# A change to a kernel

A Trainium2 kernel in raw Bass. Each change is traced through the code before it is run; then its result is given, and at the end why.

## The inputs

From the reference program:

~~~python
D_MODEL = 1024
BATCH = 1
SEQ = 256
DEPTH = 1
HEAD_DIM = 64
N_Q_HEADS = D_MODEL // HEAD_DIM
N_KV_HEADS = N_Q_HEADS // 4
Q_PER_KV = N_Q_HEADS // N_KV_HEADS
ATTN_WIDTH = N_Q_HEADS * HEAD_DIM
KV_WIDTH = N_KV_HEADS * HEAD_DIM
WINDOW = 128
ATTN_BLOCK = 128
ROPE_THETA = 10000.0
CONV_WIDTH = D_MODEL
CONV_KERNEL = 3
N_BRANCH = 2
IN_WIDTH = ATTN_WIDTH + 2 * KV_WIDTH + 3 * CONV_WIDTH + N_BRANCH * D_MODEL
N_EXPERTS = 32
TOP_K = 4
D_FF = D_MODEL
SWIGLU_LIMIT = 7.0
SWIGLU_ALPHA = 1.702
MOE_BLOCK = 128
RMS_EPS = 1e-5
kernel_name = "hybrid_swa_shortconv_moe_block"
_drawn_inputs = setup_inputs
def setup_inputs(seed: int = 0) -> dict:
    key = jax.random.key(seed)
    ks = jax.random.split(key, 20)
    f32 = jnp.float32
    nrm = lambda k, shape, s: jax.random.normal(k, shape, f32) * s
    L = DEPTH
    return {
        "x": nrm(ks[0], (BATCH, SEQ, D_MODEL), 1.0),
        "g_mix": 1.0 + nrm(ks[1], (L, D_MODEL), 0.02),
        "w_in": nrm(ks[2], (L, D_MODEL, IN_WIDTH), D_MODEL ** -0.5),
        "b_in": nrm(ks[3], (L, IN_WIDTH), 0.02),
        "sinks": nrm(ks[4], (L, N_Q_HEADS), 0.5),
        "w_conv": nrm(ks[5], (L, CONV_KERNEL, CONV_WIDTH), CONV_KERNEL ** -0.5),
        "w_attn_o": nrm(ks[6], (L, ATTN_WIDTH, D_MODEL), ATTN_WIDTH ** -0.5),
        "w_conv_o": nrm(ks[7], (L, CONV_WIDTH, D_MODEL), CONV_WIDTH ** -0.5),
        "w_out": nrm(ks[8], (L, D_MODEL, D_MODEL), D_MODEL ** -0.5),
        "g_ffn": 1.0 + nrm(ks[9], (L, D_MODEL), 0.02),
        "w_router": nrm(ks[10], (L, D_MODEL, N_EXPERTS), D_MODEL ** -0.5),
        "b_router": nrm(ks[11], (L, N_EXPERTS), 0.01),
        "w_gate": nrm(ks[12], (L, N_EXPERTS, D_MODEL, D_FF), D_MODEL ** -0.5),
        "b_gate": nrm(ks[13], (L, N_EXPERTS, D_FF), 0.02),
        "w_up": nrm(ks[14], (L, N_EXPERTS, D_MODEL, D_FF), D_MODEL ** -0.5),
        "b_up": nrm(ks[15], (L, N_EXPERTS, D_FF), 0.02),
        "w_down": nrm(ks[16], (L, N_EXPERTS, D_FF, D_MODEL), D_FF ** -0.5),
        "b_down": nrm(ks[17], (L, N_EXPERTS, D_MODEL), 0.02),
        "g_final": 1.0 + nrm(ks[18], (D_MODEL,), 0.02),
    }
def setup_inputs(seed=0):
    import zlib
    import numpy as np
    out = dict(_drawn_inputs(seed))
    spreads = {}
    factors = {'sinks': 4.911, 'b_gate': 6.776, 'b_up': 8.0, 'b_down': 6.53, 'g_final': 2.902}
    for name, (base, spread) in spreads.items():
        noise = np.random.default_rng([zlib.crc32(name.encode()), seed]).standard_normal(out[name].shape)
        drawn = base * np.exp(spread * noise) if base else spread * noise
        out[name] = __import__('jax').numpy.asarray(drawn.astype(out[name].dtype))
    for name, factor in factors.items():
        out[name] = (out[name] * factor).astype(out[name].dtype)
    return out
~~~

## The kernel

This version passes the check below. Parts that the changes do not touch are left out, as marked.

~~~python
from contextlib import ExitStack
import concourse.bass as bass
import numpy as np
from concourse import mybir
F32 = mybir.dt.float32
F32R = mybir.dt.float32r
BF16 = mybir.dt.bfloat16
I32 = mybir.dt.int32
U32 = mybir.dt.uint32
ALU = mybir.AluOpType
ACT = mybir.ActivationFunctionType
AX = mybir.AxisListType
P = 128
D = 1024
KB = D // P
T = 256
TT = T // P
HD = 64
NQ = D // HD
NKV = NQ // 4
NE = 32
TOPK = 4
EPS = 1e-5
# ... lines 24 to 30 left out
PW = 256
BQ = D // 4
NIN = 6 * NKV + 2
NP1 = NIN + 12
RING1 = 3
RUN = 4
RUNS = KB // RUN
RING = 40 // RUN
AREAS = RUN // 2
PHYS = [5, 2, 9, 3, 4, 1, 0, 6, 7, 8]
# ... lines 41 to 53 stand in the diff
C_ID, C_COL, C_FIRST = 0, 128, 136
C_TRI, C_ONE = 136, 264
C_IOTA, C_UP = 392, 456
C_SPENT = 520
C_SEL, C_M0, C_M1 = 520, 552, 680
C_COS, C_SIN = 936, 1192
C_W = C_SPENT + D
def shape_constants():
# ... lines 62 to 70 left out
    half = HD // 2
    inv = np.float32(10000.0) ** (-np.arange(half, dtype=np.float32) / np.float32(half))
    ang = np.arange(T, dtype=np.float32)[None, :] * inv[p % half][:, None]
    c[:, C_COS:C_COS + T] = np.cos(ang)
    c[:, C_SIN:C_SIN + T] = np.sin(ang) * np.where(p % HD < half, -1.0, 1.0)[:, None]
# ... lines 76 to 80 left out
class Steps:
    def __init__(self, eng, sem):
        self.eng, self.sem, self.n, self.base = eng, sem, 0, 0
# ... lines 84 to 87 left out
    def begin_loop(self, i, per_turn):
        self.at, self.per_turn, self.before = self.n, per_turn, self.base
        self.base = self.before + i * per_turn
    def end_loop(self, turns):
        assert self.n - self.at == self.per_turn, (self.n - self.at, self.per_turn)
        self.base = self.before
        self.n = self.at + self.per_turn * turns
def hybrid_block(nc, A, out):
    ctx = ExitStack()
    with ctx:
        def sb(name, shape, dt=F32):
            return ctx.enter_context(nc.sbuf_tensor(name, shape, dt))
        def sem(name):
            return ctx.enter_context(nc.semaphore(name))
        ring_at = -(-nc.sbuf_base // 32) * 32
        ring = sb("ring", [P, RING, RUN * D])
        cst = sb("cst", [P, C_W])
        xres = sb("xres", [P, TT, D])
        gbc = sb("gbc", [P, D])
        wr = sb("wr", [P, KB, NE])
        bias3 = sb("bias3", [3 * NE, 2, D], BF16)
        pick = sb("pick", [3 * NE, NE], BF16)
        chosen = sb("chosen", [3 * NE, CW], BF16)
# ... lines 111 to 118 stand in the diff
        small = sb("small", [P, 64])
        tri16 = sb("tri16", [P, 2 * P], BF16)
        pos = sb("pos", [P, TT, NE + 1])
        wgt = sb("wgt", [P, TT, NE + 1])
        Mf = sb("Mf", [P, TT, NE])
        Mb = sb("Mb", [P, TT, NE], BF16)
        cnt = sb("cnt", [P, NE])
        novt = sb("novt", [P, 1], I32)
        psum = ctx.enter_context(nc.psum_tensor("psum", [P, 8, 512], F32))
        def slot(s):
            return ring[:, s // AREAS, (s % AREAS) * KB * PW:(s % AREAS + 1) * KB * PW]
        def parts(name, at, shape):
            return nc.alloc_sbuf_tensor_at(name, shape, F32R, offset=at)
        def at_slot(s):
            return ring_at + s * KB * PW * 4
        normed_at, mt_at = at_slot(16), at_slot(17)
        normed = nc.alloc_sbuf_tensor_at("normed", [P, TT, D], F32, offset=normed_at)
        mt = nc.alloc_sbuf_tensor_at("mt", [P, KB, T], F32, offset=mt_at)
        hh = parts("hh", at_slot(4), [P, 2, KB, T])
        hH, hL = hh[:, 0], hh[:, 1]
# ... lines 139 to 141 left out
        wH, wL = w2[:, :, 0], w2[:, :, 1]
        mH, mL = parts("mH", mt_at, [P, KB, T]), parts("mL", normed_at, [P, KB, T])
        ga = mt
        gc = normed.rearrange("p t (k c) -> p (t k) c", c=T)
        kz = slot(3).rearrange("p (g h t) -> p g h t", g=NKV, h=2)
# ... lines 147 to 174 left out
        bias = work[:, 0:2 * BQ].rearrange("p (m c) -> p m c", m=2)
        bcut = nc.alloc_sbuf_tensor_at("bcut", [P, 3, 2, BQ], BF16, offset=work_at + 4 * 512)
        ysb = work[:, 3584:4096]
        ysq = work[:, 1024:3072].rearrange("p (b n) -> p b n", b=2 * TT)
        guarded = sb("guarded", [P, TT, TOPK + NE])
        lg = guarded[:, :, TOPK:TOPK + NE]
        less4 = work[:, 4840:4840 + TT * (TOPK + NE)].rearrange("p (t e) -> p t e", t=TT)
        top8 = work[:, 4976:4992].rearrange("p (t k) -> p t k", t=TT)
        below = work[:, 4912:4976].rearrange("p (t e) -> p t e", t=TT)
        tops = work[:, 4992:4994]
        more = work[:, 4608:4608 + NK * NE]
        bv = ph1[:, 2688:2688 + PW]
        wT = sb("wT", [NE, T])
        Gr = work[:, 4712:4840].rearrange("p (t c) -> p t c", t=TT)
        Mr0 = work[:, 4994:4996]
        posT = work[0:NE, 4096:4096 + T]
        ovF = work[0:NE, 4360:4360 + NK]
        ovn, ovo = work[0:NE, 4372:4373], work[0:NE, 4373:4374]
        ovE, ovK, ovR = (work[0:NE, 4380 + n * NJ:4380 + (n + 1) * NJ] for n in range(3))
        posO = work[:, 4608:4608 + TT * NJ].rearrange("p (t j) -> p t j", t=TT)
        wgtO = work[:, 4608 + 2 * NJ:4608 + 4 * NJ].rearrange("p (t j) -> p t j", t=TT)
        eid = sb("eid", [1, NJ], I32)
        ident, tri, ones = cst[:, C_ID:C_ID + P], cst[:, C_TRI:C_TRI + P], cst[:, C_ONE:C_ONE + P]
        iota = cst[:, C_IOTA:C_IOTA + CW]
        count_up = cst[:, C_UP:C_UP + CW]
        g1T, bT, wcT, g2T = parT[:, 0:8], parT[:, 8:60], parT[:, 60:84], parT[:, 84:92]
        piece_full = [sem(f"piece_full{s}") for s in range(RING1)]
        slot_full = [sem(f"slot_full{s}") for s in range(RING)]
# ... lines 203 to 209 stand in the diff
        bias_in, bias_cut, bias_rest, bias_out = sem("bias_in"), sem("bias_cut"), sem("bias_rest"), sem("bias_out")
        dve_step, act_step, pool_step = sem("dve_step"), sem("act_step"), sem("pool_step")
        ssq_ready, ms_ready, rstd_ready, normed_ready = (sem("ssq_ready"), sem("ms_ready"), sem("rstd_ready"),
                                                         sem("normed_ready"))
        par_turned, par_ready, x_turned, hT_ready = sem("par_turned"), sem("par_ready"), sem("x_turned"), sem("hT_ready")
# ... lines 215 to 217 left out
        wH_ready, first_high = sem("wH_ready"), sem("first_high")
        wL0_ready, wL1_ready = sem("wL0_ready"), sem("wL1_ready")
        hH_ready, zH_ready, zL_ready, aH_ready = sem("hH_ready"), sem("zH_ready"), sem("zL_ready"), sem("aH_ready")
# ... lines 221 to 245 left out
        gfin_in, x2g_ready, out_done = sem("gfin_in"), sem("x2g_ready"), sem("out_done")
        out_ready = [[sem(f"out_ready{t}{h}") for h in range(2)] for t in range(TT)]
        def pieces(w):
            return w.rearrange("(k p) n -> p k n", p=P)
        w_in, w_ao, w_co, w_o = (pieces(A[n][0]) for n in ("w_in", "w_attn_o", "w_conv_o", "w_out"))
        experts = [A[n].rearrange("l e (p h r) n -> (l e) p h r n", p=P, r=RUN) for n in ("w_gate", "w_up")]
        experts.append(A["w_down"].rearrange("l e (h p r) n -> (l e) p h r n", p=P, r=RUN))
        KCOL, VCOL = D // PW, D // PW + 1
        first = (D + 512) // PW
        CB, CC, CX, GA, GC = (first + 4 * n for n in range(5))
        body_cols = [0, CC, CX, CB, GA, GC]
        def phys(r):
            return PHYS[r]
# ... lines 259 to 264 stand in the diff
            def load1(s, src):
# ... lines 266 to 272 stand in the diff
            sp.dma_start(bv, A["b_in"][0:1, VCOL * PW:(VCOL + 1) * PW].partition_broadcast(P)).then_inc(small_in, 16)
            sp.dma_start(snk[:, :], A["sinks"][0:1, :].partition_broadcast(P)).then_inc(small_in, 16)
            sp.dma_start(wr[:, :, :], A["w_router"][0].rearrange("(k p) e -> p k e", p=P)).then_inc(small_in, 16)
            sp.dma_start(brt[:, :], A["b_router"][0:1, :].partition_broadcast(P)).then_inc(small_in, 16)
            sp.dma_start(g2k[:, :], A["g_ffn"][0].rearrange("(p k) -> p k", k=KB)).then_inc(small_in, 16)
# ... lines 278 to 281 left out
            def load_halves(e, p, r, wait):
# ... lines 283 to 286 left out
                for h, (a, b, full) in enumerate(cuts):
                    wait(h)
                    sp.dma_start(ring[:, s, a * D:b * D], src[:, :, a:b, :].rearrange("a p r n -> p (a r n)")).then_inc(full, 16)
            def slot_split(n):
                sp.wait_ge(wL0_ready, n + (1 - RING1))
                sp.wait_ge(wL1_ready, n + (1 - RING1))
            ahead = [(0, 1), (0, 2), (0, 3), (0, 4), (0, 5), (1, 0)]
            with sp.Fori(0, NKV - 1) as i:
                for at, (later, c) in enumerate(ahead):
                    slot_split(i * 6 + (3 + at))
                    load1((3 + at) % RING1, w_in[:, :, bass.ds(i * PW + (body_cols[c] + later) * PW, PW)])
            def place_bias(part):
# ... lines 299 to 302 left out
                for quarter in range(4):
                    sp.dma_start(bias3[(2 - part) * NE:(3 - part) * NE, :, quarter * BQ:(quarter + 1) * BQ],
                                 bcut[quarter:P:4, part, :, :]).then_inc(bias_out, 16)
# ... lines 306 to 309 left out
            for nth, src in enumerate(tail):
# ... lines 311 to 318 left out
                if nth == 3:
                    sp.dma_start(gbc[:, :], A["g_final"].rearrange("(a d) -> a d", a=1).partition_broadcast(P)).then_inc(gfin_in, 16)
                if nth == 8:
                    sp.wait_ge(pT_turned, NKV)
                    for m, name in enumerate(("b_gate", "b_up")):
                        sp.dma_start(bias[:, m, :], A[name][0].rearrange("e (q c) -> (e q) c", c=BQ)).then_inc(bias_in, 16)
                    sp.wait_ge(rotated, NKV + 1)
                    sp.wait_ge(max_ready, NKV)
                    sp.dma_start(bdn, A["b_down"][0]).then_inc(bdn_in, 16)
# ... lines 328 to 344 left out
            def expert_turn(it, first):
                for c in range(UNROLL):
                    def wait(r, s):
# ... lines 348 to 356 left out
                        if not (first and p < RING):
                            sp.wait_ge(weights_used, it * (UNROLL * EP) + (p + 1 - RING))
                        else:
                            for area in range(s * AREAS, (s + 1) * AREAS):
                                if area < RING1:
                                    slot_split(max(n for n in range(NP1) if n % RING1 == area) + RING1)
                                elif area == RING1:
# ... lines 364 to 367 left out
                    load_expert(it * UNROLL + c, c, wait)
            expert_turn(0, True)
            with sp.Fori(1, NE // UNROLL) as it:
                expert_turn(it, False)
            a, b = NE - 2, NE - 1
            pair = [(e, r) for e in (a, b) for r in range(2 * RUNS)] + [(e, r) for e in (a, b) for r in range(2 * RUNS, EP)]
            for nth, (e, r) in enumerate(pair):
# ... lines 375 to 382 left out
            with sp.If(nov > 0):
                sp.wait_ge(ov_dve, 3)
                with sp.Fori(0, nov) as j:
# ... lines 386 to 398 stand in the diff
                return psum[:, b, lo:lo + n]
            def project_T(b, n, par, src, between=None):
                high, low = src
                for m in range(2):
                    if m and between is not None:
                        between()
                    pe.wait_ge(wH_ready, n * 2 + (m + 1))
                    for k in range(KB):
                        for x in (low, high):
                            pe.matmul(bank(b, m * T, T), wH[:, par, m, k, :], x[:, k, :], start=(k == 0 and x is low),
                                      stop=False)
                    pe.wait_ge((wL0_ready, wL1_ready)[m], n + 1)
                    for k in range(KB):
                        mm = pe.matmul(bank(b, m * T, T), wL[:, par, m, k, :], high[:, k, :], start=False, stop=(k == KB - 1))
                    mm.then_inc(blocks_done, 1)
            def project_both(b, n, par, both, between=None):
                for m in range(2):
                    if m and between is not None:
                        between()
                    pe.wait_ge(wH_ready, n * 2 + (m + 1))
                    for k in range(KB):
                        pe.matmul(bank(b[m]).rearrange("p (x t) -> p x t", x=2), wH[:, par, m, k, :], both[:, :, k, :],
                                  start=(k == 0), stop=(k == KB - 1))
                    pe.wait_ge((wL0_ready, wL1_ready)[m], n + 1)
                    for k in range(KB):
                        mm = pe.matmul(bank(b[m], 0, T), wL[:, par, m, k, :], both[:, 0, k, :], start=False, stop=(k == KB - 1),
                                       skip_group_check=True)
                    mm.then_inc(blocks_done, 1)
            def project(b, n, par, src, between=None, late=None, by_rows=None):
                high, low = src
                pe.wait_ge(wH_ready, n * 2 + 2)
                def block(t, ks, within=None):
                    for k, x, w in [(k, x, wH) for k in ks for x in (low, high)] + [(k, high, wL) for k in ks]:
                        if w is wL and k == ks[0]:
                            if t == 0:
                                pe.wait_ge(wL0_ready, n + 1)
                                pe.wait_ge(wL1_ready, n + 1)
                            if within is not None:
                                within()
                        mm = pe.matmul(bank(b[t], t * PW, PW).rearrange("p (m n) -> p m n", m=2),
                                       x[:, k, t * P:(t + 1) * P], w[:, par, :, k, :],
                                       start=(k == 0 and x is low), stop=(k == KB - 1 and w is wL))
# ... lines 441 to 451 left out
                    if t and between is not None:
                        between()
                    mm = block(t, range(KB) if late is None else range(KB - 2, KB))
# ... lines 455 to 472 stand in the diff
                    pe.wait_ge((wL0_ready, wL1_ready)[m], 1)
                    for k in range(KB):
                        mm = pe.matmul(bank(banks[m], 0, T), wL[:, 0, m, k, :], high[:, k, :], start=False, stop=(k == KB - 1))
                    mm.then_inc(blocks_done, 1)
            pe.wait_ge(kz_ready, 1)
# ... lines 478 to 489 stand in the diff
            with pe.Fori(0, NKV) as i:
                project_both(Q_BANKS, i * 6 + 2, 0, hh)
                project_both(C_BANKS, i * 6 + 3, 1, hh, lambda: pe.wait_ge(bank6_read, i + 1))
                def scores():
                    pe.wait_ge(rotated, i + 2)
                    pe.wait_ge(kcur_ready, i + 1)
                    for m in range(2):
                        for h in range(2):
                            a = slice(64 * h, 64 * h + 64)
                            pe.matmul(bank((3, 7)[h], m * P, P), q[a, m, 0:P], kcur[a, 0:P], start=True, stop=True,
                                      tile_position=(64 * h, 0))
                    for m in range(2):
                        for h in range(2):
                            a = slice(64 * h, 64 * h + 64)
                            mm = pe.matmul(bank(4 + h, m * T, T), q[a, m, P:2 * P], kcur[a, :], start=True,
                                           stop=True, tile_position=(64 * h, 0))
                    mm.then_inc(scores_ready, 1)
                project_T(1, i * 6 + 4, 0, (hH, hL), scores)
                pe.wait_ge(raw_ready, i + 2)
                project_T(2, i * 6 + 5, 1, (hH, hL))
                pe.wait_ge(cc_ready, i + 1)
                project_T(0, i * 6 + 6, 0, (hH, hL))
                pe.wait_ge(p_ready, i + 1)
                for h in range(4):
                    pe.transpose(bank(3, h * P, P), sm[:, h * P:(h + 1) * P], ident)
                for n in range(8):
                    tr = pe.transpose(bank(4 + n // 4, (n % 4) * P, P), sm[:, 512 + n * P:512 + (n + 1) * P], ident)
                tr.then_inc(pT_turned, 1)
# ... lines 518 to 548 left out
            def turn_rows(i, t):
                for k in range(2):
                    at = i * PW + k * P
                    tr = pe.transpose(bank(3 + i % 3, k * T + t * P, P), xres[:, t, at:at + P], ident)
                return tr
            def turn_x1(i):
                pe.wait_ge(x1_ready, i + 1)
                for t in range(TT):
                    tr = turn_rows(i, t)
                tr.then_inc(x1_turned, 1)
# ... lines 559 to 601 left out
            pe.matmul(bank(7, 128, NE), one16, Mb[:, 1, :], start=False, stop=True).then_inc(ranks_ready, 1)
# ... lines 603 to 610 left out
            def turn_xe(nth):
                pe.wait_ge(rows_ready, nth + 1)
                for r in range(RUN):
                    tr = pe.transpose(bank(6, r * P, P), rows.rearrange("p (i r) -> p i r", r=RUN)[:, :, r], ident)
                tr.then_inc(xe_turned, 1)
            def turn_first():
                for half, came in enumerate((rows_half, rows_ready)):
                    pe.wait_ge(came, 1)
                    for r in range(2 * half, 2 * half + 2):
                        tr = pe.transpose(bank(5 + half, r * P, P), rows.rearrange("p (i r) -> p i r", r=RUN)[:, :, r], ident)
                    tr.then_inc((first_turned, xe_turned)[half], 1)
# ... lines 622 to 662 left out
            def turn_weights(j):
                pe.wait_ge(Gw_ready, j + 1)
                for t in range(TT):
                    tr = pe.transpose(bank(4, t * P, P), Gw[:, t, :, :].rearrange("p h c -> p (h c)"), ident)
                tr.then_inc(S_turned, 1)
            def turn_act(j):
                pe.wait_ge(act_ready, j + 1)
                for b in range(4):
                    tr = pe.transpose(bank(5, b * P, P), act_runs[:, b // RUN, :, b % RUN], ident)
                tr.then_inc(act_turned, 1)
            def turn_wgt():
                pe.wait_ge(wgt_ready, 1)
                for t in range(TT):
                    tr = pe.transpose(bank(6, t * P, P)[0:NE], wgt[:, t, 0:NE], ident)
                tr.then_inc(wT_turned, 1)
            def spread_down_bias():
                pe.wait_ge(bdn_in, 16)
                for t in range(TT):
                    for h in range(2):
                        pe.matmul(bank(2 * t + h), wT[:, t * P:(t + 1) * P], bdn[:, h * 512:(h + 1) * 512], start=False,
                                  stop=False, skip_group_check=True).then_inc(scattered, 1)
            def at(j, n):
                return isinstance(j, int) and j == n
            def expert(j, c, uses):
                base = (j - c) * EP if isinstance(j, int) else None
                if at(j, 0):
# ... lines 689 to 692 left out
                if not at(j, 0):
                    pe.wait_ge(S_ready, j)
                wide(4, xe, c * EP, uses, 0, base)
                if at(j, 0):
                    turn_wgt()
                if at(j, 1):
                    residual(0, 1)
                    residual(1, 1)
                wide(5, xe, c * EP + RUNS, uses, 1, base)
                if at(j, 0):
                    pe.wait_ge(wT_ready, 1)
# ... lines 704 to 710 stand in the diff
                if not at(j, 0):
                    gather(j + 1)
                pe.wait_ge(aT_ready, j + 1)
                if not at(j, 0):
# ... lines 715 to 721 left out
            def uses_in(it):
                return lambda p: it * (16 * UNROLL * EP // RING) + 16 * (p // RING + 1)
            def group(it):
                for c in range(UNROLL):
                    expert(it * UNROLL + c, c, uses_in(it))
            def last_pair():
                a, b, base, uses = NE - 2, NE - 1, (NE - 2) * EP, uses_in(NE // UNROLL)
# ... lines 729 to 745 left out
                    turn_act(b)
                    turn_weights(b)
                wide(7, aT, 4 * RUNS, uses, None, base, turn_last)
                scatter(b, b)
# ... lines 750 to 759 stand in the diff
            pe.wait_ge(nov_ready, 1)
            nov = pe.value_load(novt[0:1, 0:1], min_val=0, max_val=NJ)
            with pe.If(nov > 0):
                pe.wait_ge(xe_ready, NE)
                for t in range(TT):
                    pe.transpose(psum[0:NE, 6, t * P:(t + 1) * P], pos[:, t, 0:NE], ident)
# ... lines 766 to 773 left out
                for t in range(TT):
                    pe.matmul(bank(6, 352 + t * NJ, NJ), wT[:, t * P:(t + 1) * P], ovE, start=True, stop=True)
                for t in range(TT):
                    pe.matmul(bank(6, 352 + (2 + t) * NJ, NJ), posT[:, t * P:(t + 1) * P], ovE, start=True, stop=False)
                    mm = pe.matmul(bank(6, 352 + (2 + t) * NJ, NJ), ones[0:NE, :], ovK, start=False, stop=True)
                mm.then_inc(ov_pe, 1)
                with pe.Fori(0, nov) as j:
# ... lines 781 to 789 left out
                    turn_weights(j + NE)
                    pe.wait_ge(aT_ready, j + (NE + 1))
                    wide(7, aT, 2 * RUNS, uses, None)
# ... lines 793 to 807 stand in the diff
                    if not fresh:
                        act_e.wait_ge(blocks_done, n * 2 + (m - 3))
                    nc.scalar.copy(wH[:, par, m, :, :],
                                   slot(s).rearrange("p (k n) -> p k n", k=KB)[:, :, m * P:(m + 1) * P],
                                   ).then_inc(wH_ready, rise if m == 0 else 1)
            def split_high_in_turn(i, c):
                split_high(i * 6 + (2 + c), (2 + c) % RING1, i * 32 + 16 * ((2 + c) // RING1 + 1), c % 2)
            act_e.wait_ge(seed_ready, 1)
            nc.scalar.activation(small[:, 57:58], small[:, 56:57], ACT.Square)
            for t in range(TT):
                act_e.wait_ge(x_in[t], 16)
                nc.scalar.activation(normed[:, t, :], xres[:, t, :], ACT.Square,
# ... lines 820 to 832 stand in the diff
            ins.then_inc(raw_ready, 1)
            split_high(3, 0, 16 * 2, 1)
            act_e.wait_ge(kz_ready, 1)
# ... lines 836 to 839 left out
            with act_e.Fori(0, NKV) as i:
# ... lines 841 to 853 left out
                nc.scalar.activation(small[:, 32:40], small[:, 32:40], ACT.Exp)
                for t in range(TT):
                    for h in range(4):
                        n, at = t * 4 + h, (h * P, 512 + h * T)[t]
                        s = sm[:, at:at + (t + 1) * P]
                        ins = nc.scalar.activation(s, s, ACT.Exp, bias=small[:, 16 + n:17 + n],
                                                   accum_out=small[:, 24 + n:25 + n])
# ... lines 861 to 919 left out
            for i in range(NKV):
                if i < NKV - 2:
                    split_piece(n + i + 2)
                for t in range(TT):
# ... lines 924 to 927 left out
                    nc.scalar.activation(squares[TT * i + t], xres[:, t, i * PW:(i + 1) * PW], ACT.Square,
                                         accum_out=small[:, 12 + 4 * t + i:13 + 4 * t + i]).then_inc(ssq_ready, 1)
# ... lines 930 to 957 left out
            with act_e.Fori(1, NE // UNROLL) as it:
                for c in range(UNROLL):
# ... lines 960 to 963 left out
                    take_y(it * (UNROLL * EP) + (c + 1) * EP)
# ... lines 965 to 975 left out
            with act_e.If(nov > 0):
                with act_e.Fori(0, nov) as j:
# ... lines 978 to 981 left out
            for b in range(2 * TT):
                act_e.wait_ge(scattered, nov * 4 + (4 * NE + b + 1))
                nc.scalar.activation(ysq[:, b, :], psum[:, b, :], ACT.Square, scale=D ** -0.5,
                                     accum_out=small[:, 44 + b:45 + b]).then_inc(ssq_ready, 1)
            for t, h in ((0, 0), (0, 1), (1, 0)):
                act_e.wait_ge(rstd_ready, RSTD0 + t + 1)
# ... lines 988 to 1002 stand in the diff
                    ins = v.tensor_copy(swp[a:a + 32, :, :], raw[b:b + 32, :, :])
                steps.link(ins)
                cos = cst[:, C_COS:C_COS + T].unsqueeze(1).broadcast_to([P, 2, T])
                sin = cst[:, C_SIN:C_SIN + T].unsqueeze(1).broadcast_to([P, 2, T])
                v.tensor_tensor(dst, raw, cos, ALU.mult)
# ... lines 1008 to 1021 stand in the diff
                    v.tensor_tensor(wL[:, par, m, :, :], slot(s).rearrange("p (k n) -> p k n", k=KB)[:, :, m * P:(m + 1) * P],
                                    wH[:, par, m, :, :].bitcast(F32), ALU.subtract).then_inc(done, 1)
            def split_low_in_turn(i, c):
                split_both(i * 6 + (2 + c), (2 + c) % RING1, c % 2)
            v.memset(small[:, 56:57], 1.0).then_inc(seed_ready, 1)
            v.memset(u[:, :, 0:2], 0.0)
# ... lines 1028 to 1053 stand in the diff
            dve.wait_ge(blocks_done, 4)
            dve.wait_ge(small_in, 16 * 5)
            v.tensor_tensor(V, psum[:, 6, :].rearrange("p (t c) -> p t c", t=TT), bv.unsqueeze(1).broadcast_to([P, TT, PW]),
                            ALU.add).then_inc(bank6_read, 1)
            for h in range(2):
                ins = v.tensor_copy(sinks.rearrange("p (i h m) -> p i h m", h=2, m=2)[:, :, h, :],
                                    snk.rearrange("p (i m h) -> p i h m", h=2, m=2)[:, :, h, :])
            steps.link(ins)
# ... lines 1062 to 1068 stand in the diff
                dve.wait_ge(q_low, i * 2 + 2)
                v.tensor_tensor(raw, psum[:, Q_BANKS[0]:Q_BANKS[1] + 1, 0:T], raw, ALU.add).then_inc(raw_ready, 1)
                dve.wait_ge(raw_ready, i + 2)
                rotate(q)
                split_low_in_turn(i, 2)
                for b in range(2):
                    dve.wait_ge(cc_low, i * 2 + (b + 1))
                    ins = v.tensor_tensor(ccs[:, b, :], psum[:, C_BANKS[b], 0:T], ccs[:, b, :], ALU.add)
# ... lines 1077 to 1081 left out
                for h in range(2):
                    v.scalar_tensor_tensor(s0[:, 2 * h:2 * h + 2, :], psum[:, (3, 7)[h], 0:T].rearrange("p (m s) -> p m s", m=2),
                                           HD ** -0.5, cst[:, C_M0:C_M0 + P].unsqueeze(1).broadcast_to([P, 2, P]), ALU.mult,
                                           ALU.add)
                steps.link(v.scalar_tensor_tensor(
                    s1, psum[:, 4:6, :].rearrange("p b (h s) -> p (b h) s", h=2), HD ** -0.5,
                    cst[:, C_M1:C_M1 + T].unsqueeze(1).broadcast_to([P, 4, T]), ALU.mult, ALU.add))
                v.tensor_reduce(small[:, 8:12], s0, AX.X, ALU.max)
                steps.link(v.tensor_reduce(small[:, 12:16], s1, AX.X, ALU.max))
                mx = small[:, 8:16].rearrange("p (t h) -> p t h", t=TT)
                sink = sinks[:, bass.ds(i * 4, 4)].unsqueeze(1).broadcast_to([P, TT, 4])
                steps.link(v.tensor_tensor(mx, mx, sink, ALU.max))
                v.tensor_tensor(small[:, 32:40].rearrange("p (t h) -> p t h", t=TT), sink, mx, ALU.subtract)
                v.tensor_scalar(small[:, 16:24], small[:, 8:16], -1.0, None, ALU.mult).then_inc(max_ready, 1)
# ... lines 1096 to 1115 left out
                v.tensor_tensor(s1, s1, small[:, 44:48].unsqueeze(2).broadcast_to([P, 4, T]), ALU.mult).then_inc(p_ready, 1)
# ... lines 1117 to 1126 left out
                v.tensor_tensor(aL[:, bass.ds(i * 2, 2), :].rearrange("p m t -> p (m t)"), psum[:, 6, :],
                                aH[:, bass.ds(i * 2, 2), :].rearrange("p m t -> p (m t)").bitcast(F32),
                                ALU.subtract).then_inc(bank6_read, 1)
# ... lines 1130 to 1134 left out
            for i in range(NKV):
                if i:
                    dve.wait_ge(merged_ready, i)
                if i == 1:
                    dve.wait_ge(bias_cut, 1)
                    v.tensor_tensor(bias, bias, bcut[:, 0, :, :], ALU.subtract).then_inc(bias_rest, 1)
                if i == 2:
                    dve.wait_ge(bias_cut, 2)
                    dve.wait_ge(bias_rest, 1)
                    v.tensor_tensor(bcut[:, 2, :, :], bias, bcut[:, 1, :, :], ALU.subtract).then_inc(bias_rest, 1)
                for gate, tmp in ((gc, raw), (ga, swp)):
# ... lines 1146 to 1152 left out
                    v.tensor_tensor(flat(tmp), summed, flat(gate[:, 2 * i:2 * i + 2, :]), ALU.mult).then_inc(branch_read, 1)
                    n += 1
                dve.wait_ge(branch_read, 2 * (i + 1))
                v.tensor_tensor(raw, raw, swp, ALU.add).then_inc(msum_ready, 1)
                dve.wait_ge(mH_ready, i + 1)
                v.tensor_tensor(mL[:, 2 * i:2 * i + 2, :], raw, mH[:, 2 * i:2 * i + 2, :].bitcast(F32),
                                ALU.subtract).then_inc(merged_ready, 1)
# ... lines 1160 to 1163 left out
            def mean_rows(t):
                dve.wait_ge(ssq_ready, SSQ0 - 1 + t)
                v.scalar_tensor_tensor(small[:, 8 + t:9 + t], sums[:, t, NKV - 1:NKV], 1.0 / D, small[:, 6 + t:7 + t], ALU.mult,
                                       ALU.add).then_inc(ms_ready, 1)
# ... lines 1168 to 1176 left out
            for i in range(NKV):
# ... lines 1178 to 1194 left out
                if i == NKV - 2:
                    dve.wait_ge(ssq_ready, 2 + 2 * (NKV - 1))
# ... lines 1197 to 1206 left out
            v.tensor_tensor(below, lg, top8[:, :, 0:1].broadcast_to([P, TT, NE]), ALU.subtract).then_inc(shifted_ready, 1)
# ... lines 1208 to 1233 left out
            def swiglu(j, used):
# ... lines 1235 to 1241 left out
                v.scalar_tensor_tensor(act, uc, 1.0, gm, ALU.add, ALU.mult).then_inc(act_ready, 1)
# ... lines 1243 to 1249 left out
            def take_xe(nth):
                dve.wait_ge(xe_turned, nth + 1)
                for h in range(RUNS):
                    to, turned, gain = gained(h)
                    ins = v.tensor_tensor(to, turned, gain.unsqueeze(2).broadcast_to([P, RUN, CW]), ALU.mult)
                ins.then_inc(xe_ready, 1)
            for half in range(2):
                dve.wait_ge((first_turned, xe_turned)[half], 1)
                rs = slice(2 * half, 2 * half + 2)
                v.tensor_tensor(xe.rearrange("p (h r) c -> p h r c", h=RUNS)[:, :, rs],
                                psum[:, 5 + half, :].rearrange("p (r h c) -> p h r c", r=RUN, h=RUNS)[:, :, rs],
                                g2k.rearrange("p (h r) -> p h r", h=RUNS)[:, :, rs].unsqueeze(3).broadcast_to([P, RUNS, 2, CW]),
                                ALU.mult).then_inc((xe_half, xe_ready)[half], 1)
# ... lines 1263 to 1267 left out
            v.tensor_copy(novt[:, :], small[:, 54:55]).then_inc(nov_ready, 1)
# ... lines 1269 to 1289 left out
            with dve.If(nov > 0):
# ... lines 1291 to 1295 left out
                v.tensor_reduce(ovn, ovF, AX.X, ALU.add).then_inc(ov_dve, 1)
# ... lines 1297 to 1305 left out
                v.tensor_copy(small[:, 61:62], small[:, 0:1]).then_inc(ov_dve, 1)
# ... lines 1307 to 1321 left out
            def times_gain(b):
                dve.wait_ge(ssq_ready, SSQ0 + b + 1)
                t, at = b // 2, slice((b % 2) * 512, (b % 2 + 1) * 512)
                v.tensor_tensor(normed[:, t, at], psum[:, b, :], gbc[:, at], ALU.mult).then_inc(x2g_ready, 1)
            def mean_square(t):
                dve.wait_ge(ssq_ready, SSQ0 + 2 * t + 2)
                v.tensor_scalar(small[:, 48 + t:49 + t], small[:, 44 + 2 * t:45 + 2 * t], small[:, 45 + 2 * t:46 + 2 * t], EPS,
                                ALU.add, ALU.add).then_inc(ms_ready, 1)
# ... lines 1330 to 1335 left out
            v.scalar_tensor_tensor(normed[:, 1, 512:D], psum[:, 3, :], small[:, 53:54], gbc[:, 512:D], ALU.mult,
                                   ALU.mult).then_inc(out_ready[1][1], 1)
        @block.gpsimd
        def _(pool):
            g = nc.gpsimd
            g.memset(kz, 0.0).then_inc(kz_ready, 1)
            pool.wait_ge(cst_in, 16)
            for t in range(TT):
                pool.wait_ge(ms_ready, t + 1)
# ... lines 1345 to 1358 stand in the diff
                for c in range(1, 7):
                    if c == 4:
                        pool.wait_ge(scores_ready, i + 1)
# ... lines 1362 to 1365 left out
                    if c == 5:
                        pool.wait_ge(zH_ready, i + 1)
                        g.tensor_tensor(zL[:, bass.ds(i * 2, 2), :], ycv, zH[:, bass.ds(i * 2, 2), :].bitcast(F32),
                                        ALU.subtract).then_inc(zL_ready, 1)
            for t in range(TT):
                pool.wait_ge(ms_ready, 3 + t)
                g.tensor_tensor(small[:, 10 + t:11 + t], small[:, 8 + t:9 + t], cst[:, C_COL + 1:C_COL + 2],
# ... lines 1373 to 1379 left out
            with pool.Fori(1, NE) as j:
# ... lines 1381 to 1388 left out
            for t in range(TT):
                pool.wait_ge(ms_ready, RSTD0 + t + 1)
# ... lines 1391 to 1408 left out
~~~

## The check

Each version is built for the chip and then run in the instruction-level simulator with its race detector on. The run must end, and the outputs must be finite and agree with the reference within bounds. A version can fail by a data race, a semaphore race, a deadlock, NaN or inf, wrong values, a read of memory that it has not written, or a refusal by the build. The simulator fills memory that was never written with NaN and refuses most reads of bytes that still belong to an earlier tile.

## Change 1, to the kernel above

~~~diff
--- before.py
+++ after.py
@@ -41,13 +41,12 @@
 EARLY = 5
 EP = 3 * RUNS
 UNROLL = 5
-MID = NE // UNROLL // 2
 FREED = (0, 1, 4)
 LAST = NE * EP - 1
 HALVED = (EP, *(RING + p for p in FREED), LAST - 3, LAST - 2, LAST - 1, LAST)
 SSQ0 = 2 + 2 * NKV
 RSTD0 = 4
-WARM, KEEP_WARM = 4, 2
+WARM, KEEP_WARM = 3, 1
 PAIRS = ((4, 5), (0, 1), (2, 3))
 Q_BANKS, C_BANKS = (2, 3), (0, 6)
 assert EP * UNROLL % RING == 0 and NE % UNROLL == 2
@@ -111,8 +110,9 @@
         g2k = sb("g2k", [P, KB])
         work_at = -(-nc.sbuf_base // 32) * 32
         work = sb("work", [P, 5120])
-        params = sb("params", [92, P])
+        params = sb("params", [84, P])
         parT = sb("parT", [P, 92])
+        mix_rows = work[0:8, 3072:3200]
         snk = sb("snk", [P, NQ])
         sinks = sb("sinks", [P, NQ])
         brt = sb("brt", [P, NE])
@@ -203,7 +203,9 @@
         weights_used = sem("weights_used")
         half_full, half_used = [sem(f"half_full{p}") for p in HALVED], sem("half_used")
         quarter_full = sem("quarter_full")
+        first_in = sem("first_in")
         x_in = [sem(f"x_in{t}") for t in range(TT)]
+        mix_in = sem("mix_in")
         par_in, cst_in, rest_in, small_in = sem("par_in"), sem("cst_in"), sem("rest_in"), sem("small_in")
         seed_ready = sem("seed_ready")
         picked, pick_ready = sem("picked"), sem("pick_ready")
@@ -259,6 +261,8 @@
         def out_bank(i, t):
             n = NIN + 2 * NKV + i
             return n % 3 if t == 0 else {0: 5, NKV - 1: (n + 1) % 3}.get(i, n % 3)
+        def turned(k):
+            return psum[:, 0, 0:T] if k == 0 else psum[:, 3 + k // 2, (k % 2) * T:(k % 2 + 1) * T]
         block = ctx.enter_context(nc.Block())
         @block.sync
         def _(sp):
@@ -266,7 +270,10 @@
                 sp.dma_start(slot(s).rearrange("p (k n) -> p k n", k=KB), src).then_inc(piece_full[s], 16)
             for t in range(TT):
                 sp.dma_start(xres[:, t, :], A["x"][0, t * P:(t + 1) * P, :]).then_inc(x_in[t], 16)
-            load1(0, w_in[:, :, KCOL * PW:(KCOL + 1) * PW])
+            for half, full in enumerate((first_in, piece_full[0])):
+                ks = slice(4 * half, 4 * half + 4)
+                sp.dma_start(slot(0).rearrange("p (k n) -> p k n", k=KB)[:, ks],
+                             w_in[:, ks, KCOL * PW:(KCOL + 1) * PW]).then_inc(full, 16)
             load1(1, w_in[:, :, VCOL * PW:(VCOL + 1) * PW])
             load1(2, w_in[:, :, 0:PW])
             sp.dma_start(cst[:, C_FIRST:C_W], A["constants"][:, C_FIRST:C_W]).then_inc(rest_in, 16)
@@ -386,13 +393,11 @@
                     sp.wait_ge(ysb_ready, j + NE)
                     e = sp.value_load(eid[0:1, bass.ds(j, 1)], min_val=0, max_val=NE - 1)
                     load_expert(e, 0, lambda r, s: True)
-            for t in range(TT):
-                h0 = (0, 512)[t]
-                if t == 0:
-                    sp.wait_ge(out_ready[t][0], 1)
-                sp.wait_ge(out_ready[t][1], 1)
-                sp.dma_start(out[0, t * P:(t + 1) * P, h0:D], normed[:, t, h0:D]).then_inc(out_done, 16)
-            sp.wait_ge(out_done, 16 * 3)
+            for t, h in ((0, 0), (0, 1), (1, 1), (1, 0)):
+                sp.wait_ge(out_ready[t][h], 1)
+                at = slice(h * 512, (h + 1) * 512)
+                sp.dma_start(out[0, t * P:(t + 1) * P, at], normed[:, t, at]).then_inc(out_done, 16)
+            sp.wait_ge(out_done, 16 * 4)
         @block.tensor
         def _(pe):
             def bank(b, lo=0, n=512):
@@ -455,18 +460,19 @@
                 mm.then_inc(blocks_done, 2)
             def turn_normed(done):
                 for t in range(TT):
-                    pe.wait_ge(normed_ready, t + 1)
                     for k in range(KB):
-                        tr = pe.transpose(bank(3 + k // 2, (k % 2) * T + t * P, P), normed[:, t, k * P:(k + 1) * P], ident)
-                        if t == TT - 1 and k % 2:
+                        if k % 2 == 0:
+                            pe.wait_ge(normed_ready, 4 * t + k // 2 + 1)
+                        tr = pe.transpose(turned(k)[:, t * P:(t + 1) * P], normed[:, t, k * P:(k + 1) * P], ident)
+                        if t == TT - 1 and (k == 0 or k % 2):
                             tr.then_inc(done, 1)
             def project_first(banks, src):
                 high, low = src
                 for k in range(KB):
                     pe.wait_ge(hT_ready, k + 1)
+                    if k % 4 == 0:
+                        pe.wait_ge(first_high, k // 4 + 1)
                     for m in range(2):
-                        if k == 0:
-                            pe.wait_ge(first_high, m + 1)
                         for x in (low, high):
                             pe.matmul(bank(banks[m], 0, T), wH[:, 0, m, k, :], x[:, k, :], start=(k == 0 and x is low), stop=False)
                 for m in range(2):
@@ -478,12 +484,14 @@
             for n in range(WARM):
                 pe.matmul(bank(2), kz[:, 0, 0, 0:P], kz[:, 0, :, :].rearrange("p h t -> p (h t)"), start=True, stop=True)
             pe.wait_ge(cst_in, 16)
-            pe.wait_ge(par_in, 64)
-            pe.transpose(bank(7, 0, 92), params[:, :], ident[0:92, 0:92]).then_inc(par_turned, 1)
+            pe.wait_ge(mix_in, 16)
+            pe.transpose(bank(7, 0, 8), mix_rows, ident[0:8, 0:8]).then_inc(par_turned, 1)
             turn_normed(x_turned)
+            pe.wait_ge(par_in, 48)
+            pe.transpose(bank(2, 0, 84), params[:, :], ident[0:84, 0:84]).then_inc(par_turned, 1)
             pe.wait_ge(kz_ready, 1)
             for n in range(KEEP_WARM):
-                pe.matmul(bank(2), kz[:, 0, 0, 0:P], kz[:, 0, :, :].rearrange("p h t -> p (h t)"), start=True, stop=True)
+                pe.matmul(bank(1), kz[:, 0, 0, 0:P], kz[:, 0, :, :].rearrange("p h t -> p (h t)"), start=True, stop=True)
             pe.wait_ge(par_ready, 1)
             project_first((7, 1), (hH, hL))
             project((6, 6), 1, 1, (hH, hL))
@@ -704,7 +712,7 @@
                     gather(j + 1)
                 else:
                     scatter(j, j)
-                if at(j, MID * UNROLL + 1):
+                if at(j, UNROLL - 1):
                     spread_down_bias()
                 turn_act(j)
                 turn_weights(j)
@@ -750,10 +758,7 @@
                 pe.wait_ge(aT_ready, b + 1)
                 wide(7, aT_last, 5 * RUNS, uses, None, base)
             group(0)
-            with pe.Fori(1, MID) as it:
-                group(it)
-            group(MID)
-            with pe.Fori(MID + 1, NE // UNROLL) as it:
+            with pe.Fori(1, NE // UNROLL) as it:
                 group(it)
             last_pair()
             scatter(NE, NE)
@@ -793,15 +798,11 @@
                     scatter(j + (NE + 1), j + (NE + 1))
         @block.scalar
         def _(act_e):
+            act_e.dma_start(mix_rows, A["g_mix"][0].rearrange("(r c) -> r c", c=P)).then_inc(mix_in, 16)
             act_e.dma_start(cst[:, 0:C_FIRST], A["constants"][:, 0:C_FIRST]).then_inc(cst_in, 16)
-            act_e.dma_start(params[0:8, :], A["g_mix"][0].rearrange("(r c) -> r c", c=P)).then_inc(par_in, 16)
-            act_e.dma_start(params[8:60, :], A["b_in"][0].rearrange("(r c) -> r c", c=P)).then_inc(par_in, 16)
-            act_e.dma_start(params[60:84, :], A["w_conv"][0].rearrange("j (r c) -> (j r) c", c=P)).then_inc(par_in, 16)
-            act_e.dma_start(params[84:92, :], A["g_ffn"][0].rearrange("(r c) -> r c", c=P)).then_inc(par_in, 16)
-            def square_sums(col):
-                for t in range(TT):
-                    nc.scalar.activation(normed[:, t, :], xres[:, t, :], ACT.Square,
-                                         accum_out=small[:, col + t:col + t + 1]).then_inc(ssq_ready, 1)
+            act_e.dma_start(params[0:52, :], A["b_in"][0].rearrange("(r c) -> r c", c=P)).then_inc(par_in, 16)
+            act_e.dma_start(params[52:76, :], A["w_conv"][0].rearrange("j (r c) -> (j r) c", c=P)).then_inc(par_in, 16)
+            act_e.dma_start(params[76:84, :], A["g_ffn"][0].rearrange("(r c) -> r c", c=P)).then_inc(par_in, 16)
             def split_high(n, s, uses, par, fresh=False, rise=1):
                 act_e.wait_ge(piece_full[s], uses)
                 for m in range(2):
@@ -820,13 +821,13 @@
                                      accum_out=small[:, t:t + 1]).then_inc(ssq_ready, 1)
             act_e.wait_ge(par_ready, 1)
             for k in range(KB):
-                act_e.wait_ge(x_turned, k // 2 + 1)
-                nc.scalar.activation(hH[:, k, :], psum[:, 3 + k // 2, (k % 2) * T:(k % 2 + 1) * T], ACT.Copy,
+                act_e.wait_ge(x_turned, k + 1 if k < 2 else k // 2 + 2)
+                nc.scalar.activation(hH[:, k, :], turned(k), ACT.Copy,
                                      scale=g1T[:, k:k + 1]).then_inc(hH_ready, 1)
-            act_e.wait_ge(first_high, 2)
             split_high(1, 1, 16, 1, fresh=True, rise=3)
             split_high(2, 2, 16, 0)
             act_e.wait_ge(blocks_done, 2)
+            act_e.wait_ge(par_ready, 2)
             for b in range(2):
                 ins = nc.scalar.activation(raw[:, b, :], psum[:, (7, 1)[b], 0:T], ACT.Identity,
                                            bias=bT[:, 2 * KCOL + b:2 * KCOL + b + 1])
@@ -988,15 +989,10 @@
                 act_e.wait_ge(x2g_ready, 2 * t + h + 1)
                 done = normed[:, t, h * 512:(h + 1) * 512]
                 nc.scalar.activation(done, done, ACT.Copy, scale=small[:, 52 + t:53 + t]).then_inc(out_ready[t][h], 1)
-            act_e.wait_ge(out_ready[1][0], 1)
-            act_e.dma_start(out[0, P:2 * P, 0:512], normed[:, 1, 0:512]).then_inc(out_done, 16)
         @block.vector
         def _(dve):
             v = nc.vector
             steps = Steps(dve, dve_step)
-            def ms(col):
-                v.tensor_scalar(small[:, col + 2:col + 4], small[:, col:col + 2], 1.0 / D, EPS, ALU.mult,
-                                ALU.add).then_inc(ms_ready, 1)
             def rotate(dst):
                 for quarter in range(4):
                     a, b = 32 * quarter, 32 * (quarter ^ 1)
@@ -1008,14 +1004,9 @@
                 steps.link(v.tensor_tensor(swp, swp, sin, ALU.mult))
                 v.tensor_tensor(dst, dst, swp, ALU.add).then_inc(rotated, 1)
             def split_low(n, par):
-                if isinstance(n, int) and n == 0:
-                    dve.wait_ge(first_high, 2)
-                else:
-                    dve.wait_ge(wH_ready, n * 2 + 2)
-                s = (n if isinstance(n, int) else par[0]) % RING1
-                p2 = n % 2 if isinstance(n, int) else par[1]
-                v.tensor_tensor(wL[:, p2, 1, :, :], slot(s).rearrange("p (k n) -> p k n", k=KB)[:, :, P:2 * P],
-                                wH[:, p2, 1, :, :].bitcast(F32), ALU.subtract).then_inc(wL1_ready, 1)
+                dve.wait_ge(first_high, 2)
+                v.tensor_tensor(wL[:, par, 1, :, :], slot(n).rearrange("p (k n) -> p k n", k=KB)[:, :, P:2 * P],
+                                wH[:, par, 1, :, :].bitcast(F32), ALU.subtract).then_inc(wL1_ready, 1)
             def split_both(n, s, par):
                 for m, done in enumerate((wL0_ready, wL1_ready)):
                     dve.wait_ge(wH_ready, n * 2 + (m + 1))
@@ -1028,26 +1019,38 @@
             v.memset(guarded[:, :, 0:TOPK], MASKED)
             v.memset(pos[:, :, NE:NE + 1], 0.0)
             v.memset(wgt[:, :, NE:NE + 1], 0.0)
-            for t in range(TT):
+            def first_weights(half):
+                ks = slice(4 * half, 4 * half + 4)
+                dve.wait_ge((first_in, piece_full[0])[half], 16)
+                v.tensor_copy(wH[:, 0, :, ks, :].rearrange("p m k n -> p k m n"),
+                              slot(0).rearrange("p (k m n) -> p k m n", k=KB, m=2)[:, ks]).then_inc(first_high, 1)
+            def mean_rows_in(t):
                 dve.wait_ge(ssq_ready, t + 1)
                 v.tensor_scalar(small[:, 2 + t:3 + t], small[:, t:t + 1], 1.0 / D, EPS, ALU.mult, ALU.add).then_inc(ms_ready, 1)
+            mean_rows_in(0)
             for t in range(TT):
                 dve.wait_ge(rstd_ready, t + 1)
-                v.tensor_scalar(normed[:, t, :], xres[:, t, :], small[:, 4 + t:5 + t], None, ALU.mult).then_inc(normed_ready, 1)
-            dve.wait_ge(par_turned, 1)
-            v.tensor_copy(parT[:, :], psum[:, 7, 0:92]).then_inc(par_ready, 1)
-            dve.wait_ge(piece_full[0], 16)
-            for m in range(2):
-                v.tensor_copy(wH[:, 0, m, :, :],
-                              slot(0).rearrange("p (k n) -> p k n", k=KB)[:, :, m * P:(m + 1) * P]).then_inc(first_high, 1)
+                for quarter in range(4):
+                    at = slice(quarter * PW, (quarter + 1) * PW)
+                    v.tensor_scalar(normed[:, t, at], xres[:, t, at], small[:, 4 + t:5 + t], None, ALU.mult).then_inc(normed_ready, 1)
+                    if t == 0 and quarter == 1:
+                        mean_rows_in(1)
+                if t == 0:
+                    dve.wait_ge(par_turned, 1)
+                    v.tensor_copy(parT[:, 0:8], psum[:, 7, 0:8]).then_inc(par_ready, 1)
+            first_weights(0)
             dve.wait_ge(par_ready, 1)
             for k in range(KB):
-                dve.wait_ge(hH_ready, 2 * (k // 2) + 2)
-                v.scalar_tensor_tensor(hL[:, k, :], psum[:, 3 + k // 2, (k % 2) * T:(k % 2 + 1) * T], g1T[:, k:k + 1],
+                if k == 2:
+                    first_weights(1)
+                dve.wait_ge(hH_ready, k + 1 if k < 2 else 2 * (k // 2) + 2)
+                v.scalar_tensor_tensor(hL[:, k, :], turned(k), g1T[:, k:k + 1],
                                        hH[:, k, :].bitcast(F32), ALU.mult, ALU.subtract).then_inc(hT_ready, 1)
-            split_low(0, None)
-            split_low(1, None)
-            split_low(2, None)
+            dve.wait_ge(par_turned, 2)
+            v.tensor_copy(parT[:, 8:92], psum[:, 2, 0:84]).then_inc(par_ready, 1)
+            split_low(0, 0)
+            for n in (1, 2):
+                split_both(n, n, n % 2)
             dve.wait_ge(raw_ready, 1)
             dve.wait_ge(rest_in, 16)
             rotate(kT)
@@ -1062,7 +1065,6 @@
             v.tensor_tensor(wr[:, :, :], wr[:, :, :], g2T.unsqueeze(2).broadcast_to([P, KB, NE]), ALU.mult)
             v.tensor_copy(pick[:, :], cst[0:3 * NE, C_SEL:C_SEL + NE]).then_inc(pick_ready, 1)
             steps.link(v.tensor_copy(tri16[:, :], cst[:, C_TRI:C_TRI + 2 * P]))
-            dve.wait_ge(wL0_ready, 3)
             with dve.Fori(0, NKV) as i:
                 steps.begin_loop(i, 10)
                 split_low_in_turn(i, 1)
@@ -1345,14 +1347,10 @@
                 g.tensor_tensor(small[:, 4 + t:5 + t], small[:, 2 + t:3 + t], cst[:, C_COL + 1:C_COL + 2],
                                 ALU.pow).then_inc(rstd_ready, 1)
             def split_low(n, s, par):
-                if isinstance(n, int) and n == 0:
-                    pool.wait_ge(first_high, 1)
-                else:
-                    pool.wait_ge(wH_ready, n * 2 + 1)
+                pool.wait_ge(first_high, 2)
                 g.tensor_tensor(wL[:, par, 0, :, :], slot(s).rearrange("p (k n) -> p k n", k=KB)[:, :, 0:P],
                                 wH[:, par, 0, :, :].bitcast(F32), ALU.subtract).then_inc(wL0_ready, 1)
-            for n in range(3):
-                split_low(n, n, n % 2)
+            split_low(0, 0, 0)
             pool.wait_ge(kz_ready, 5)
             g.tensor_copy(kcur, kd[:, 0, :]).then_inc(kcur_ready, 1)
             with pool.Fori(0, NKV) as i:
~~~

### Trace

1. Hunks in order.
 - Constants: `MID` goes; `WARM, KEEP_WARM = 3, 1`.
 - Buffers: `params` has 84 rows; `mix_rows = work[0:8, 3072:3200]`; new semaphores `first_in`, `mix_in`.
 - `turned(k)`: k=0 in bank 0, the rest in banks 3 to 6.
 - SP: slot 0 is loaded in two halves (`first_in`, `piece_full[0]`); the output leaves in four DMAs.
 - PE: `turn_normed` waits per quarter; `project_first` waits `first_high` at k=0 and 4; parameters are turned in two parts (banks 7 and 2); `KEEP_WARM` uses bank 1; `spread_down_bias` moves to j=4; the expert loops merge.
 - ACT: new DMAs and `x_turned` counts; the `first_high` wait goes; a `par_ready` 2 wait comes.
 - DVE: quartered normalisation, `first_weights`, `split_both` for n=1, 2; `dve.wait_ge(wL0_ready, 3)` goes.
 - Pool: `split_low` only for n=0, waiting `first_high` 2.

2. Parameters. b_in has 6656 = 52*128 values, the convolution 3*8 = 24 rows, g_ffn 8 rows: 52+24+8 = 84. Copied to `parT[:, 8:92]`, they fall at 8:60, 60:84 and 84:92, which match `bT`, `wcT`, `g2T`. The three DMAs raise `par_in` to 48, which PE waits for. `mix_rows` is written by an ACT-queue DMA, and PE waits `mix_in` 16 before reading it. The early layout of `work` is partly left out; `bv` ends at column 2944 of `ph1`, whose base is not printed.

3. Does DVE read `g2T` before its own copy has landed? Its only explicit `par_ready` wait is for 1. It later waits `raw_ready` 1, however, and ACT raises that after `act_e.wait_ge(par_ready, 2)`. The read of `g2T` is thereby ordered, and `bT` on ACT is covered directly.

4. `turn_normed` counts. DVE makes four increments per t, so `4 * t + k // 2 + 1` runs 1..4, then 5..8; quarter q covers k = 2q and 2q+1. `x_turned` rises at t=1 for k = 0, 1, 3, 5, 7. ACT waits 1, 2, 3, 3, 4, 4, 5, 5, each the increment covering its k. DVE waits `hH_ready` 1, 2, 4, 4, 6, 6, 8, 8, so ACT has left a bank before DVE reads it. No pair of readers meets in a bank.

5. Are banks 0, 1, 2 and 7 free for their next writers? Bank 7: DVE copies eight columns, then `par_ready` 1, which PE awaits before `project_first`. Bank 1 has only PE's warm matmul, and then `start=True`. Bank 2: the DVE copy precedes `split_both(1, ...)` on the same in-order queue, and PE awaits `wL1_ready` 2 in `project((6, 6), 1, ...)` before the Q projection writes banks 2 and 3. Bank 0 is read by DVE before `hT_ready` 1.

6. Could the normalisation deadlock? DVE issues `mean_rows_in(0)` after `ssq_ready` 1, Pool answers `rstd_ready` 1, and two quarters later `mean_rows_in(1)` needs `ssq_ready` 2, which ACT gives with no input from DVE beyond the seed. DVE's wait on `par_turned` 1 needs only PE's warm-up and two DMAs. PE's first normalised quarter is already there. Nothing cycles.

7. Slot 0 in halves. `first_weights(0)` waits `first_in` 16 and copies k 0..3; both views are [P, 4, 2, 128] with three free dimensions. `first_weights(1)` waits `piece_full[0]` 16 and copies k 4..7. PE waits `first_high` 1 at k=0 and 2 at k=4. Pool and DVE read the whole slot only after `first_high` 2. The later use count of `piece_full[0]` stays 16 per load.

8. ACT no longer waits `first_high` 2. `split_high(1, 1, ..., rise=3)` writes parity 1 and brings `wH_ready` to 3 with its first increment and to 4 with its second. No printed n=0 reader uses `wH_ready`. `split_high(2, 2, 16, 0)` reuses parity 0 after `blocks_done` 1 and 2, which follow the low-part waits. The write itself has a closing chain only as good as those low-part waits.

9. Who increments `wL0_ready`? Before, Pool made increments 1, 2 and 3, and `dve.wait_ge(wL0_ready, 3)` separated them from DVE's in the loop. Now Pool makes one, in `split_low(0, 0, 0)` after `first_high` 2. DVE makes the next ones in `split_both(1, 1, 1)` and `split_both(2, 2, 0)`.
 Is DVE's first increment ordered after Pool's? DVE's last waits before it are `par_turned` 2 (PE, before `project_first`), `first_high` 2 (its own), `wH_ready` 3; none of its earlier waits follows Pool's increment. ACT gives `wH_ready` 3 after `hH` and `piece_full[1]`; no Pool increment of `wL0_ready` lies behind it. So nothing orders the two.

10. PE in `project_first` waits `wL0_ready` 1 for m=0, then reads `wL[:, 0, 0]`, which Pool writes. If Pool is slow, DVE's n=1, m=0 increment brings the count to 1 and PE's wait passes with Pool's subtraction unfinished. SP's `slot_split(3)` also waits 1 and could reload slot 0 under Pool's read.
 Likely timing favours Pool: it starts at `first_high` 2, while DVE still has six `hL` operations, the copy and its own split. Timing is no ordering. The Trainium skill's Architecture page says the engines run in parallel and synchronise only through semaphores.

11. Does a later wait rescue it? `split_both(2, ...)` needs `wH_ready` 5, thus `blocks_done` 1, thus PE's suspect wait itself. The n=1 increment remains loose. `wL1_ready` is raised only by DVE, so it has no such trouble.

12. Rest. `at(j, UNROLL - 1)` is true for the Python integer j=4 in `group(0)`, after `wT_ready`, and `bdn_in` is awaited. Its four `scattered` increments come earlier; the intermediate waits on them are left out. Output: `out_ready` (0,0), (0,1), (1,0) come from ACT, (1,1) from DVE; four DMAs make 64, as awaited.

13. Weighing. Values on the expected schedule look right, and neither a cycle nor an illegal operand appeared. The fault is `wL0_ready`: Pool's and DVE's first increments are unordered, and PE's wait for 1 can be met by either. That holds on every schedule as a missing order, while the stale `wL` read behind it needs a slow Pool. The forecast is a report of a semaphore race on `wL0_ready`.

Verdict before the run: it fails with a semaphore race (chance of passing: 10 in 100).

### Result

The version failed with a semaphore race.

~~~text
SemaphoreRace: SP (I-84) waits for semaphore $156 wL0_ready >= 1, which can be met by Pool (I-4429) (incremented it to 1) and also by DVE (I-3539) (incremented it to 2): on hardware the wait may pass after either.
~~~

## Trying a fix

Steps 9 and 10 found it. The message's Pool increment to 1 is the one in `split_low(0, 0, 0)`, the DVE increment to 2 is most likely that of `split_both(1, 1, 1)`, and SP's `wL0_ready` >= 1 is `slot_split(3)`. DVE must wait for Pool's increment before its own.

~~~diff
--- before.py
+++ after.py
@@ -1050,4 +1050,5 @@
             v.tensor_copy(parT[:, 8:92], psum[:, 2, 0:84]).then_inc(par_ready, 1)
             split_low(0, 0)
+            dve.wait_ge(wL0_ready, 1)
             for n in (1, 2):
                 split_both(n, n, n % 2)
~~~

DVE's wait for 1 can be met only by Pool, since DVE's own increments follow it in its queue. Every later count of `wL0_ready` is then ordered, for PE and SP alike. Pool needs only `first_high` 2 and earlier steps, so no cycle arises. No count changes. The remaining risk is a second fault in left-out lines, likely around `mix_rows` in `work` or the earlier `spread_down_bias`. Chance of passing: 85 in 100.

The patched version passed the check.

The pass confirms that the added wait, alone, removes the race on `wL0_ready` in the simulator; the patched version was not run on a chip. It cures the fault: Pool's increment now precedes all of DVE's. Given up is the overlap of DVE's `split_both(1, ...)` with Pool's subtraction for n = 0. The rest of the change stands, and the printed lines show no other place to mend.

## Why change 1 failed

For a wait for at least a count that the waiting engine does not yet know to be reached, where each increment is 1 as on `wL0_ready`, an increment that it did not count is safe only when it is ordered after the wait or after the increments that the wait counted. DVE's was ordered after neither. The passing kernel gave increments 1, 2 and 3 to Pool alone, and `dve.wait_ge(wL0_ready, 3)` kept DVE's later ones behind them.

A chip can be harmed: the engines run in parallel and only semaphores order them. With a slow Pool, SP could reload slot 0 while Pool reads it, and PE's wait for 1 in `project_first` could pass before `wL[:, 0, 0]` is written (not run).

The trace in hindsight. The forecast before the run was right. Step 9 decided it, listing both writers of `wL0_ready` and the removed wait; step 10 named SP's wait for 1, the one in the message, beside PE's. The recounts of steps 2, 4 and 8 hold: 52 + 24 + 8 = 84 rows, `x_turned` waits 1, 2, 3, 3, 4, 4, 5, 5, and `wH_ready` 3 after the first increment of `rise=3`. The early layout of `work` in step 2 and the intermediate `scattered` waits in step 12 rested on left-out lines; the patched version's pass in the simulator clears both there. The stale `wL` read of step 10 was not run.

To carry over. When increments of a counting semaphore move from one engine to another, list who makes each count. For each wait, check that every increment it does not count is ordered after that wait or after the increments that it counts, above all where a wait that gave this order was removed.
